# A change to a kernel

A Trainium2 kernel in raw Bass. Each change is traced through the code before it is run; then its result is given, and at the end why.

## The inputs

From the reference program:

~~~python
D_MODEL = 1024
BATCH = 1
SEQ = 256
DEPTH = 2
N_MIXERS = 3
D_FF = 2816
RMS_EPS = 1e-6
S5_WIDTH = D_MODEL
S5_GROUP = 16
S5_GROUPS = S5_WIDTH // S5_GROUP
S5_STATE = 64
S5_CHUNK = 128
S5_DT_MIN = 1e-3
S5_DT_MAX = 1e-1
SB_HEAD_DIM = 64
SB_HEADS = D_MODEL // SB_HEAD_DIM
SB_BLOCK = 128
LRU_WIDTH = D_MODEL
LRU_BLOCK_WIDTH = 256
LRU_BLOCKS = LRU_WIDTH // LRU_BLOCK_WIDTH
LRU_CONV = 4
LRU_C = 8.0
N_S5 = len(range(0, DEPTH, N_MIXERS))
N_SB = len(range(1, DEPTH, N_MIXERS))
N_LRU = len(range(2, DEPTH, N_MIXERS))
kernel_name = "hybrid_s5_stickbreak_rglru_macaron"
~~~

The reference program's inputs, by name, type and shape:

~~~text
x: float32 [1, 256, 1024]
ffn1_norm: float32 [2, 1024]
ffn1_w_in: float32 [2, 1024, 5632]
ffn1_w_out: float32 [2, 2816, 1024]
mix_norm: float32 [2, 1024]
ffn2_norm: float32 [2, 1024]
ffn2_w_in: float32 [2, 1024, 5632]
ffn2_w_out: float32 [2, 2816, 1024]
final_norm: float32 [1024]
s5_w_in: float32 [1, 1024, 1024]
s5_lam_re: float32 [1, 64, 64]
s5_lam_im: float32 [1, 64, 64]
s5_log_dt: float32 [1, 64]
s5_b_re: float32 [1, 64, 64, 16]
s5_b_im: float32 [1, 64, 64, 16]
s5_c_re: float32 [1, 64, 16, 64]
s5_c_im: float32 [1, 64, 16, 64]
s5_d: float32 [1, 1024]
s5_w_out: float32 [1, 1024, 2048]
sb_w_qkv: float32 [1, 1024, 3072]
sb_w_out: float32 [1, 1024, 1024]
lru_w_in: float32 [0, 1024, 2048]
lru_conv_w: float32 [0, 4, 1024]
lru_conv_b: float32 [0, 1024]
lru_w_a: float32 [0, 4, 256, 256]
lru_b_a: float32 [0, 4, 256]
lru_w_x: float32 [0, 4, 256, 256]
lru_b_x: float32 [0, 4, 256]
lru_lambda: float32 [0, 1024]
lru_w_out: float32 [0, 1024, 1024]
~~~

## The kernel

This version passes the check below. Parts that the changes do not touch are left out, as marked.

~~~python
import math
from contextlib import ExitStack
import concourse.bass as bass
from concourse import mybir
F32, F32R, BF16, I32 = mybir.dt.float32, mybir.dt.float32r, mybir.dt.bfloat16, mybir.dt.int32
ALU = mybir.AluOpType
ACT = mybir.ActivationFunctionType
P = 128
SEQ = 256
D = 1024
DF = 2816
KB = D // P
NF = DF // P
EPS = 1e-6
RAW = 3
RING = 4
FFN_UNITS = 3 * NF
S5_IN, S5_OUT = KB, 2 * KB
FFN_BASE = [0, FFN_UNITS + S5_IN + S5_OUT]
S5_BASE = FFN_UNITS
FFN_BASE += [FFN_BASE[1] + FFN_UNITS]
ATT_BASE = FFN_BASE[2] + FFN_UNITS
FFN_BASE += [ATT_BASE + 4 * KB]
UNITS = FFN_BASE[3] + FFN_UNITS
BODY = 4
TURNS = (NF - 2) // BODY
assert (NF - 2) % BODY == 0 and (3 * BODY) % RAW == 0 and (3 * BODY) % RING == 0
GROUP, STATE = 16, 64
PAIRS = 32
CH = 2 * GROUP
STEPS = 4
CHUNKS = SEQ // STEPS
QUARTERS = 4
QP = PAIRS // QUARTERS
HEAD = 64
NEG = -1e30
TWO_PI = 2 * math.pi
C1 = 6.28125
C2 = 2029 / 1048576
C3 = TWO_PI - C1 - C2
def gate_unit(base, f):
    return base + 3 * f - 1
def trunk(nc, x_in, gains, wstream, lam_re, lam_im, log_dt, b_re, b_im, c_re, c_im, skip, out):
    with ExitStack() as ctx:
        def sb(name, shape, dt=F32):
            return ctx.enter_context(nc.sbuf_tensor(name, shape, dt))
        def sem(name):
            return ctx.enter_context(nc.semaphore(name))
# ... lines 49 to 62 left out
        ident = sb("ident", [P, P])
        par = sb("par", [P, 20, PAIRS])
        par_i = sb("par_i", [P, PAIRS], I32)
        skip_col = sb("skip_col", [P, PAIRS])
        arena = sb("arena", [P, 26 * 1024])
        with nc.sbuf_tensor("low_part", [P, 4096], F32) as low:
# ... lines 69 to 72 left out
        toep = arena[:, 4096:8192].rearrange("p (a s) -> p a s", a=PAIRS)
        state_out = arena[:, 8192:16384].rearrange("p (r a s) -> p r a s", r=2, a=PAIRS)
        b_pow = arena[:, 16384:24576].rearrange("p (r a s) -> p r a s", r=2, a=PAIRS)
        c_zero = arena[:, 24576:26624].rearrange("p (r a s) -> p r a s", r=2, a=PAIRS)
        b_raw = arena[:, 0:1024].rearrange("p (r a h) -> p r a h", r=2, a=PAIRS)
        c_raw = arena[:, 1024:2048].rearrange("p (r a h) -> p r a h", r=2, a=PAIRS)
        prep_tmp = arena[:, 2048:4096].rearrange("p (r a s) -> p r a s", r=2, a=PAIRS)
        rot = arena[:, 16384:20480].rearrange("p (r a c) -> p r a c", r=2, a=PAIRS)
        rho = arena[:, 20480:22528].rearrange("p (a c) -> p a c", a=PAIRS)
        u = arena[:, 22528:24576].rearrange("p (a c) -> p a c", a=PAIRS)
        rot_tmp = arena[:, 24576:26624].rearrange("p (r a c) -> p r a c", r=2, a=PAIRS)
        skip_tmp = arena[:, 16384:20480].rearrange("p (a s) -> p a s", a=PAIRS)
        state = arena[:, 24576:25600].rearrange("p (k a c) -> p k a c", k=2, a=QP)
        pool_tmp = arena[:, 25600:26624].rearrange("p (k a c) -> p k a c", k=2, a=QP)
        mod = tmp[:, :, :, :].rearrange("p a b t -> p (a b t)").rearrange("p (k n) -> p k n", k=4)
# ... lines 88 to 102 left out
        acc = ctx.enter_context(nc.psum_tensor("acc", [P, 4, 512], F32))
        gu = ctx.enter_context(nc.psum_tensor("gu", [P, 2, 512], F32))
        mx = ctx.enter_context(nc.psum_tensor("mx", [P, 2, 512], F32))
# ... lines 106 to 108 left out
        gain_loaded, s5_loaded = sem("gain_loaded"), sem("s5_loaded")
# ... lines 110 to 114 left out
        gu_scaled, silu_ready, h_ready = sem("gu_scaled"), sem("silu_ready"), sem("h_ready")
        hhi_ready, hlo_ready = sem("hhi_ready"), sem("hlo_ready")
        const_ready, eps_ready = sem("const_ready"), sem("eps_ready")
        par_dve, par_act = sem("par_dve"), sem("par_act")
        matrices_ready, turned, kernels_done = sem("matrices_ready"), sem("turned"), sem("kernels_done")
        prep_dve, prep_act = sem("prep_dve"), sem("prep_act")
        rot_ready = sem("rot_ready")
# ... lines 122 to 134 left out
        def z_of(q):
            return u[:, QP * q:QP * (q + 1), :].rearrange("p a c -> p (a c)").rearrange(
                "p (j i h) -> p j i h", j=STEPS, i=4)
        def turned_z(q):
            return (gu, mx)[q // 2][:, q % 2, :].rearrange("p (j t c) -> p t c j", j=STEPS, t=2)
        def diagonal(t):
            return bass.AP(t.tensor, t.offset, [list(t.ap[0]), [256, 2], [1, P]])
        block = ctx.enter_context(nc.Block())
        def slot(ring, unit):
            return unit % ring
        @block.sync
        def _(sp):
            def load(unit, s, turn):
                if turn is not None:
                    sp.wait_ge(lo_ready, turn)
                sp.dma_start(raw[:, s, :], wstream[unit] if isinstance(unit, int)
                             else wstream[bass.ds(unit, 1)].rearrange("a p n -> (a p) n")).then_inc(raw_in[s], 16)
            for s in range(RAW):
                load(s, s, None)
                if s < 2:
                    sp.dma_start(x[:, 4 * s:4 * s + 4, :], x_in[:, 4 * s:4 * s + 4, :]).then_inc(x_loaded[s], 16)
            turns = UNITS // RAW
            with sp.Fori(1, turns) as i:
                for s in range(RAW):
                    load(RAW * i + s, s, RAW * i + (s - RAW + 1))
            for unit in range(RAW * turns, UNITS):
                load(unit, slot(RAW, unit), unit - RAW + 1)
            for d in range(KB):
                sp.wait_ge(y_ready, d + 1)
                sp.dma_start(out[:, d, :], g_out[:, d, :]).then_inc(stored, 16)
            sp.wait_ge(stored, 16 * KB)
        @block.scalar
        def _(act):
            def split_hi(unit, s_raw, s_ring, known=None):
                act.wait_ge(raw_in[s_raw], 16 * (known if known is not None else unit // RAW + 1))
                if not isinstance(unit, int) or unit >= RING:
                    act.wait_ge(unit_done, unit - RING + 1)
                act.activation(w_hi[:, s_ring, :], raw[:, s_raw, :], ACT.Copy).then_inc(hi_ready, 1)
            def split_after(done):
                if done + RING < UNITS:
                    n = done + RING
                    split_hi(n, n % RAW, n % RING)
            def silu(n, f):
                act.wait_ge(gu_scaled, NF * n + f + 1)
                act.activation(tmp[:, f % 2, 2, :], tmp[:, f % 2, 0, :], ACT.Silu).then_inc(silu_ready, 1)
            def round_h(n, f):
                act.wait_ge(h_ready, NF * n + f + 1)
                act.activation(h_hi[:, f % 2, :], tmp[:, f % 2, 3, :], ACT.Copy).then_inc(hhi_ready, 1)
# ... lines 183 to 190 left out
            def ffn_first(n, norm_index):
                root(norm_index)
                split_after(FFN_BASE[n])
                silu(n, 0)
                split_after(FFN_BASE[n] + 1)
                round_h(n, 0)
            def ffn_second(n):
                g = gate_unit(FFN_BASE[n], 1)
                split_after(g)
                silu(n, 1)
                split_after(g + 1)
                round_h(n, 1)
                split_after(g + 2)
            def ffn_turn(n, i):
                base = FFN_BASE[n]
                for m in range(BODY):
                    g0 = gate_unit(base, 2 + m)
                    f0 = NF * n + 2 + m
                    for k in range(3):
# ... lines 210 to 222 left out
                        act.activation(w_hi[:, n0 % RING, :], raw[:, n0 % RAW, :],
                                       ACT.Copy).then_inc(hi_ready, 1)
            def ffn_loop(n, first, last):
                with act.Fori(first, last) as i:
                    ffn_turn(n, i)
            def norm_block(n, d):
                if n == 0:
                    act.wait_ge(x_loaded[d // 4], 16)
                    act.wait_ge(gain_loaded, 16)
                else:
                    act.wait_ge(x_ready, KB * (n - 1) + d + 1)
                act.activation(g_hi[:, d, :], x[:, d, :], ACT.Copy,
                               scale=gain[:, n, d:d + 1]).then_inc(ghi_ready, 1)
                if d == 0:
                    if n:
                        act.wait_ge(sum_ready, n)
                    act.activation(ssq[:, :], x[:, d, :], ACT.Square).then_inc(sq_ready, 1)
                else:
                    if d >= 3:
                        act.wait_ge(sq_added, (KB - 1) * n + d - 2)
                    act.activation(tmp[:, d % 2, 0, :], x[:, d, :], ACT.Square).then_inc(sq_ready, 1)
            def norm(n):
                for d in range(KB):
                    norm_block(n, d)
            def s5_parameters():
                pr = lambda k: par[:, k, :]
                act.wait_ge(s5_loaded, 16 * 9)
                act.activation(pr(3), pr(2), ACT.Exp).then_inc(par_act, 1)
                act.wait_ge(par_dve, 1)
                act.activation(pr(6), pr(4), ACT.Exp).then_inc(par_act, 1)
                act.wait_ge(par_dve, 2)
                act.activation(pr(9), pr(7), ACT.Sin).then_inc(par_act, 1)
                act.activation(pr(10), pr(8), ACT.Sin).then_inc(par_act, 1)
            def s5_prepare():
                for k in range(1, 16, 2):
                    act.wait_ge(turned, k + 1)
                    act.activation(state_in[k // 8][:, 4 * (k % 8):4 * (k % 8) + 4, :],
                                   mx[:, 1, :].rearrange("p (a s) -> p a s", a=4), ACT.Copy).then_inc(prep_act, 1)
            def s5_mixer():
                b = S5_BASE
# ... lines 263 to 265 left out
                def gelu(q):
                    act.wait_ge(y_done, q + 1)
                    act.activation(z_of(q), acc[:, q, :].rearrange("p (i j h) -> p j i h", i=4, j=STEPS),
                                   ACT.Gelu_apprx_tanh).then_inc(z_ready, 1)
                def round_z(q):
                    act.wait_ge(z_turned, q + 1)
                    act.activation(m_hi[:, 2 * q:2 * q + 2, :].rearrange("p t (c j) -> p t c j", j=STEPS),
                                   turned_z(q), ACT.Copy).then_inc(m_hi_ready, 2)
# ... lines 274 to 340 left out
            def last_squares():
                for d in range(KB):
                    act.wait_ge(x_ready, 5 * KB + d + 1)
                    act.activation(squares_out[:, d, :], x[:, d, :], ACT.Square).then_inc(sq_ready, 1)
# ... lines 345 to 351 left out
            for unit in (2, 3):
                split_hi(unit, unit % RAW, unit % RING)
            ffn_first(0, 0)
            s5_parameters()
            ffn_second(0)
            ffn_loop(0, 0, PREP_TURN)
            s5_prepare()
            ffn_loop(0, PREP_TURN, TURNS)
            norm(1)
# ... lines 361 to 376 left out
        def _(dve):
            count = [0]
            def step(ins):
                count[0] += 1
                ins.then_inc(dve_step, 1)
                dve.wait_ge(dve_step, count[0])
            def split_lo(n):
                dve.wait_ge(hi_ready, n + 1)
                dve.tensor_tensor(w_lo[:, n % RING, :], raw[:, n % RAW, :], w_hi[:, n % RING, :].bitcast(F32),
                                  ALU.subtract).then_inc(lo_ready, 1)
            def split_after(done):
                if done + RING < UNITS:
                    split_lo(done + RING)
            def scale_gu(m, wait_units):
                dve.wait_ge(unit_done, wait_units)
                dve.tensor_tensor(tmp[:, m, 0:2, :], gu[:, m, :].rearrange("p (r t) -> p r t", r=2),
                                  rstd[:, :].unsqueeze(1).broadcast_to([P, 2, SEQ]), ALU.mult).then_inc(gu_scaled, 1)
# ... lines 394 to 401 left out
            def ffn_first(n, norm_index):
                root(norm_index)
                scale_gu(0, FFN_BASE[n] + 2)
                split_after(FFN_BASE[n])
                hidden(0, NF * n + 1)
                split_after(FFN_BASE[n] + 1)
            def ffn_second(n):
                g = gate_unit(FFN_BASE[n], 1)
                split_after(g)
                scale_gu(1, g + 2)
                split_after(g + 1)
                hidden(1, NF * n + 2)
                split_after(g + 2)
# ... lines 415 to 431 left out
            def ffn_loop(n, first, last):
                with dve.Fori(first, last) as i:
                    ffn_turn(n, i)
            def root(n):
                dve.wait_ge(root_ready, n + 1)
                dve.reciprocal(rstd[:, :], rstd[:, :]).then_inc(rstd_ready, 1)
                dve.wait_ge(rstd_ready, n + 1)
            def low_part(n, d):
                dve.wait_ge(ghi_ready, KB * n + d + 1)
                dve.scalar_tensor_tensor(g_lo[:, d, :], x[:, d, :], gain[:, n, d:d + 1], g_hi[:, d, :].bitcast(F32),
                                         ALU.mult, ALU.subtract).then_inc(g_ready, 1)
            def ffn_update(n, bank):
                if bank < 3:
                    dve.wait_ge(acc_ready, 3 * n + bank + 1)
                else:
                    dve.wait_ge(unit_done, FFN_BASE[n] + FFN_UNITS)
                two = x[:, 2 * bank:2 * bank + 2, :].rearrange("p k t -> p (k t)")
                dve.scalar_tensor_tensor(two, acc[:, bank, :], 0.5, two, ALU.mult, ALU.add).then_inc(x_ready, 2)
            def norm(n, layer):
                for bank in range(5):
                    if bank < 4:
                        ffn_update(layer, bank)
                    if bank:
                        dve.wait_ge(x_ready, KB * (n - 1) + 2 * bank)
                        low_part(n, 2 * bank - 2)
                        low_part(n, 2 * bank - 1)
            def s5_parameters():
                pr = lambda k: par[:, k, :]
                tt_ = lambda a, b_, c, op: dve.tensor_tensor(pr(a), pr(b_), pr(c), op)
                tt = lambda *o: step(tt_(*o))
                dve.wait_ge(par_act, 1)
                tt(4, 0, 3, ALU.mult)
                tt_(5, 1, 3, ALU.mult).then_inc(par_dve, 1)
                dve.wait_ge(par_dve, 1)
                step(dve.tensor_scalar(par_i[:, :], pr(5), 1 / TWO_PI, None, ALU.mult))
                step(dve.tensor_copy(pr(11), par_i[:, :]))
                step(dve.scalar_tensor_tensor(pr(7), pr(11), -C1, pr(5), ALU.mult, ALU.add))
                step(dve.scalar_tensor_tensor(pr(7), pr(11), -C2, pr(7), ALU.mult, ALU.add))
                step(dve.scalar_tensor_tensor(pr(7), pr(11), -C3, pr(7), ALU.mult, ALU.add))
                step(dve.tensor_scalar(pr(7), pr(7), 0.5, None, ALU.mult))
                step(dve.scalar_tensor_tensor(pr(8), pr(7), -1.0, pr(7), ALU.mult, ALU.max))
                dve.tensor_scalar(pr(8), pr(8), -1.0, math.pi / 2, ALU.mult, ALU.add).then_inc(par_dve, 1)
                dve.wait_ge(par_dve, 2)
                dve.wait_ge(par_act, 4)
                step(dve.scalar_tensor_tensor(pr(13), pr(9), 2.0, pr(10), ALU.mult, ALU.mult))
                tt(11, 9, 9, ALU.mult)
                step(dve.tensor_scalar(pr(12), pr(11), -2.0, 1.0, ALU.mult, ALU.add))
                tt(14, 6, 12, ALU.mult)
                tt(15, 6, 13, ALU.mult)
                tt(3, 0, 0, ALU.mult)
                tt(4, 1, 1, ALU.mult)
                tt(3, 3, 4, ALU.add)
                step(dve.reciprocal(pr(3), pr(3)))
                step(dve.tensor_scalar(pr(5), pr(14), -1.0, None, ALU.add))
                tt(7, 5, 0, ALU.mult)
                tt(8, 15, 1, ALU.mult)
                tt(9, 15, 0, ALU.mult)
                tt(10, 5, 1, ALU.mult)
                tt(7, 7, 8, ALU.add)
                tt(9, 9, 10, ALU.subtract)
                tt(16, 7, 3, ALU.mult)
                tt(17, 9, 3, ALU.mult)
                for _ in range(2):
                    tt(7, 12, 12, ALU.mult)
                    tt(8, 13, 13, ALU.mult)
                    step(dve.scalar_tensor_tensor(pr(9), pr(12), 2.0, pr(13), ALU.mult, ALU.mult))
                    tt(12, 7, 8, ALU.subtract)
                    step(dve.tensor_copy(pr(13), pr(9)))
                tt(18, 6, 6, ALU.mult)
                tt_(19, 18, 18, ALU.mult).then_inc(par_dve, 1)
            def s5_prepare():
                for k in range(0, 16, 2):
                    dve.wait_ge(turned, k + 1)
                    dve.tensor_copy(state_in[k // 8][:, 4 * (k % 8):4 * (k % 8) + 4, :],
                                    mx[:, 0, :].rearrange("p (a s) -> p a s", a=4)).then_inc(prep_dve, 1)
                for k in range(8):
                    dve.wait_ge(kernels_done, k + 1)
                    src = mx[0:CH, k % 2, :].rearrange("p (a s) -> p a s", a=4)
                    for j in range(STEPS):
                        last = dve.tensor_copy(toep[CH * j:CH * (j + 1), 4 * k:4 * k + 4, CH * j:P],
                                               src[:, :, 0:P - CH * j])
                    last.then_inc(prep_dve, 1)
            def s5_scale_u(q):
                dve.wait_ge(unit_done, S5_BASE + 2 * q + 2)
                if q == 0:
                    dve.wait_ge(rot_ready, 1)
                for j in range(STEPS):
                    for i in range(4):
                        src = acc[CH * i:CH * (i + 1), q, :].rearrange("p (t c j) -> p t c j", t=2, j=STEPS)[:, :, :, j]
                        r = rstd[CH * i:CH * (i + 1), :].rearrange("p (c j) -> p c j", j=STEPS)[:, :, j]
                        dst = u[CH * j:CH * (j + 1), QP * q:QP * (q + 1), :].rearrange(
                            "p (t i) c -> p t i c", t=2)[:, :, i, :]
                        last = dve.tensor_tensor(dst, src, r.unsqueeze(1).broadcast_to([CH, 2, CHUNKS]), ALU.mult)
                last.then_inc(u_ready, 1)
# ... lines 526 to 599 left out
            def attention():
# ... lines 601 to 646 left out
                for cb in range(KB):
                    dve.wait_ge(unit_done, b + 3 * KB + cb + 1)
                    dve.tensor_tensor(x[:, cb, :], x[:, cb, :], gu[:, cb % 2, 0:SEQ], ALU.add).then_inc(x_ready, 1)
                    if cb:
                        low_part(5, cb - 1)
# ... lines 652 to 660 left out
            split_lo(2)
            split_lo(3)
            ffn_first(0, 0)
            s5_parameters()
            ffn_second(0)
            ffn_loop(0, 0, PREP_TURN)
            s5_prepare()
# ... lines 668 to 690 left out
        def _(pe):
# ... lines 692 to 724 left out
            def ffn_first(n, norm_index):
                if n:
                    pe.wait_ge(gu_scaled, NF * n - 1)
                if n == 1:
                    pe.wait_ge(mix_read, KB - 1)
                if n == 3:
                    pe.wait_ge(x_ready, 5 * KB - 1)
                two_units(gu[:, 0, :], FFN_BASE[n], g_ready, KB * norm_index, g_hi, g_lo)
                squares(norm_index)
            def ffn_second(n):
                g = gate_unit(FFN_BASE[n], 1)
                if n:
                    pe.wait_ge(gu_scaled, NF * n)
                if n == 1:
                    pe.wait_ge(mix_read, KB)
                if n == 3:
                    pe.wait_ge(x_ready, 5 * KB)
                pe.wait_ge(lo_ready, g + 1)
                column_unit(gu[:, 1, 0:SEQ], g % RING)
                pe.wait_ge(lo_ready, g + 2)
                column_unit(gu[:, 1, SEQ:2 * SEQ], (g + 1) % RING)
                pe.wait_ge(lo_ready, g + 3)
                pe.wait_ge(hlo_ready, NF * n + 1)
                down_unit((g + 2) % RING, 0, first=True)
            def ffn_loop(n, first, last):
                base = FFN_BASE[n]
                with pe.Fori(first, last) as i:
                    for m in range(BODY):
                        g0 = gate_unit(base, 2 + m)
                        f0 = NF * n + 2 + m
                        pe.wait_ge(gu_scaled, BODY * i + (f0 - 1))
                        pe.wait_ge(lo_ready, 3 * BODY * i + (g0 + 1))
                        column_unit(gu[:, m % 2, 0:SEQ], g0 % RING)
                        pe.wait_ge(lo_ready, 3 * BODY * i + (g0 + 2))
                        column_unit(gu[:, m % 2, SEQ:2 * SEQ], (g0 + 1) % RING)
                        pe.wait_ge(lo_ready, 3 * BODY * i + (g0 + 3))
                        pe.wait_ge(hlo_ready, BODY * i + f0)
                        down_unit((g0 + 2) % RING, (m + 1) % 2)
# ... lines 763 to 767 left out
            def s5_prepare():
                pe.wait_ge(matrices_ready, 1)
                pe.wait_ge(const_ready, 1)
                for k in range(16):
                    if k >= 2:
                        pe.wait_ge((prep_dve, prep_act)[k % 2], k // 2)
                    for a in range(4):
                        mm = pe.transpose(mx[:, k % 2, P * a:P * (a + 1)], b_pow[:, k // 8, 4 * (k % 8) + a, :],
                                          ident[:, :])
                    mm.then_inc(turned, 1)
                for k in range(8):
                    if k == 0:
                        pe.wait_ge(prep_dve, 8)
                    elif k == 1:
                        pe.wait_ge(prep_act, 8)
                    else:
                        pe.wait_ge(prep_dve, 8 + k - 1)
                    for a in range(4):
                        pair = 4 * k + a
                        for r in range(2):
                            pe.matmul(mx[0:CH, k % 2, P * a:P * a + CH], b_pow[:, r, pair, 3 * CH:4 * CH],
                                      c_zero[:, r, pair, :], start=r == 0, stop=r == 1)
                        for r in range(2):
                            mm = pe.matmul(mx[0:CH, k % 2, P * a + CH:P * (a + 1)], b_pow[:, r, pair, 3 * CH:4 * CH],
                                           state_out[:, r, pair, 0:3 * CH], start=r == 0, stop=r == 1)
                    mm.then_inc(kernels_done, 1)
            def s5_inflow(q):
                pe.wait_ge(u_ready, q + 1)
                if q >= 2:
                    pe.wait_ge(inflow_read, q - 1)
                bank = (gu, mx)[q % 2]
                for a in range(QP):
                    for r in range(2):
                        mm = pe.matmul(bank[:, r, CHUNKS * a:CHUNKS * (a + 1)], state_in[r][:, QP * q + a, :],
                                       u[:, QP * q + a, :], start=True, stop=True)
                mm.then_inc(inflow_done, 1)
                for a in range(QP):
                    pe.matmul(y_of(q, a), u[:, QP * q + a, :], toep[:, QP * q + a, :],
                              start=a % 4 == 0, stop=False, skip_group_check=True)
            def y_of(q, a):
                rows = slice(CHUNKS * (a // 4), CHUNKS * (a // 4 + 1))
                return acc[rows, q, P * (a % 4):P * (a % 4 + 1)]
# ... lines 810 to 825 left out
                def project(k):
                    pe.wait_ge(lo_ready, b + k + 1)
                    column_unit(acc[:, k // 2, SEQ * (k % 2):SEQ * (k % 2 + 1)], (b + k) % RING)
# ... lines 829 to 969 left out
        def _(pool):
            count = [0]
            def step(ins):
                count[0] += 1
                ins.then_inc(pool_step, 1)
                pool.wait_ge(pool_step, count[0])
            def norm(n):
                for d in range(1, KB):
                    pool.wait_ge(sq_ready, KB * n + d + 1)
                    if d > 1:
                        pool.wait_ge(sq_added, (KB - 1) * n + d - 1)
                    pool.tensor_tensor(ssq[:, :], ssq[:, :], tmp[:, d % 2, 0, :], ALU.add).then_inc(sq_added, 1)
                pool.wait_ge(sq_added, (KB - 1) * (n + 1))
                pool.sem_inc(ssq_ready, 1)
            def halves(fn):
                for g2 in range(2):
                    fn(slice(STATE * g2, STATE * (g2 + 1)), slice(GROUP * g2, GROUP * (g2 + 1)))
            def times(dst_re, dst_im, re, im, l_re, l_im, t, conj):
                tt = pool.tensor_tensor
                step(tt(t[0], re, l_re, ALU.mult))
                step(tt(t[1], im, l_im, ALU.mult))
                step(tt(dst_re, t[0], t[1], ALU.add if conj else ALU.subtract))
                step(tt(t[0], im, l_re, ALU.mult))
                step(tt(t[1], re, l_im, ALU.mult))
                step(tt(dst_im, t[0], t[1], ALU.subtract if conj else ALU.add))
            def s5_matrices():
                pool.wait_ge(s5_loaded, 16 * 9)
                pool.wait_ge(par_dve, 3)
                wide = lambda k, n: par[:, k, :].unsqueeze(2).broadcast_to([P, PAIRS, n])
                t = [prep_tmp[:, r, :, 0:GROUP] for r in range(2)]
                base_b = [b_pow[:, r, :, 3 * CH:4 * CH] for r in range(2)]
                for r in range(2):
                    step(pool.tensor_tensor(t[0], b_raw[:, r], wide(16, GROUP), ALU.mult))
                    step(pool.tensor_tensor(t[1], b_raw[:, 1 - r], wide(17, GROUP), ALU.mult))
                    halves(lambda rows, cols: step(pool.tensor_tensor(
                        base_b[r][rows, :, cols], t[0][rows], t[1][rows], (ALU.subtract, ALU.add)[r])))
                    halves(lambda rows, cols: step(pool.tensor_scalar(
                        c_zero[rows, r, :, cols], c_raw[rows, r], (1.0, -1.0)[r], None, ALU.mult)))
                t = [prep_tmp[:, r] for r in range(2)]
                l_re, l_im = wide(14, CH), wide(15, CH)
                for j in (2, 1, 0):
                    blk = [[b_pow[:, r, :, CH * k:CH * (k + 1)] for r in range(2)] for k in (j, j + 1)]
                    times(*blk[0], *blk[1], l_re, l_im, t, False)
                for j in range(STEPS):
                    dst = [state_out[:, r, :, CH * j:CH * (j + 1)] for r in range(2)]
                    src = [state_out[:, r, :, CH * (j - 1):CH * j] if j else c_zero[:, r] for r in range(2)]
                    times(*dst, *src, l_re, l_im, t, True)
            def s5_tables():
                pool.wait_ge(prep_dve, 16)
                pool.wait_ge(prep_act, 8)
                wide = lambda k, n: par[:, k, :].unsqueeze(2).broadcast_to([P, PAIRS, n])
                step(pool.tensor_tensor(skip_tmp, ident[:, :].unsqueeze(1).broadcast_to([P, PAIRS, P]),
                                        skip_col[:, :].unsqueeze(2).broadcast_to([P, PAIRS, P]), ALU.mult))
                step(pool.tensor_tensor(toep, toep, skip_tmp, ALU.add))
                step(pool.memset(rot[:, 0, :, 0:1], 1.0))
                step(pool.memset(rot[:, 1, :, 0:1], 0.0))
                step(pool.tensor_scalar(rho, par[:, 19, :].unsqueeze(2).broadcast_to([P, PAIRS, CHUNKS]), 1.0, None,
                                        ALU.mult))
                step(pool.memset(rho[:, :, 0:1], 0.0))
                n = 1
                while n < CHUNKS:
                    t = [rot_tmp[:, r, :, 0:n] for r in range(2)]
                    times(rot[:, 0, :, n:2 * n], rot[:, 1, :, n:2 * n], rot[:, 0, :, 0:n], rot[:, 1, :, 0:n],
                          wide(12, n), wide(13, n), t, False)
                    n *= 2
                    if n < CHUNKS:
                        t = [rot_tmp[:, r, :, 0] for r in range(2)]
                        s_ = rot_tmp[:, 0, :, 1]
                        step(pool.tensor_tensor(t[0], par[:, 12, :], par[:, 12, :], ALU.mult))
                        step(pool.tensor_tensor(t[1], par[:, 13, :], par[:, 13, :], ALU.mult))
                        step(pool.tensor_tensor(s_, par[:, 12, :], par[:, 13, :], ALU.mult))
                        step(pool.tensor_tensor(par[:, 12, :], t[0], t[1], ALU.subtract))
                        step(pool.tensor_scalar(par[:, 13, :], s_, 2.0, None, ALU.mult))
            def s5_imaginary(q):
# ... lines 1044 to 1050 left out
                pool.tensor_tensor(state[:, 1, :, 1:CHUNKS], pool_tmp[:, 0, :, 0:CHUNKS - 1],
                                   pool_tmp[:, 1, :, 0:CHUNKS - 1], ALU.add).then_inc(imag_ready, 1)
                pool.wait_ge(imag_ready, q + 1)
            def attention_masks():
                pool.wait_ge(x_ready, 2 * KB)
                step(pool.memset(nones, -1.0))
                step(pool.memset(keep, 1.0))
                step(pool.memset(big, 0.0))
                step(pool.affine_select(out=ntri, in_=nones, compare_op=ALU.is_ge, fill=0.0, base=0,
                                        pattern=[[-1, P]], channel_multiplier=1))
                step(pool.affine_select(out=keep, in_=keep, compare_op=ALU.is_gt, fill=0.0, base=0,
                                        pattern=[[1, P]], channel_multiplier=-1))
                step(pool.affine_select(out=big, in_=big, compare_op=ALU.is_gt, fill=NEG, base=0,
                                        pattern=[[1, P]], channel_multiplier=-1))
                step(pool.tensor_copy(ident_b, ident[:, :]))
                pool.tensor_copy(big_b, big).then_inc(att_const, 1)
            step(pool.memset(ident[:, :], 0.0))
            step(pool.affine_select(out=ident[:, :], in_=ident[:, :], compare_op=ALU.not_equal, fill=1.0, base=0,
                                    pattern=[[-1, P]], channel_multiplier=1))
            pool.memset(ones[:, :], 1.0).then_inc(const_ready, 1)
            norm(0)
            for dst, src in ((par[:, 0, :], lam_re), (par[:, 1, :], lam_im),
                             (par[0:STATE, 2, :], log_dt[0:1, :].broadcast_to([STATE, PAIRS])),
                             (par[STATE:P, 2, :], log_dt[1:2, :].broadcast_to([STATE, PAIRS])),
                             (b_raw[:, 0], b_re), (b_raw[:, 1], b_im), (c_raw[:, 0], c_re), (c_raw[:, 1], c_im),
                             (skip_col[:, :], skip)):
                pool.dma_start(dst, src).then_inc(s5_loaded, 16)
            step(pool.memset(b_pow[:, :, :, 3 * CH:4 * CH], 0.0))
            step(pool.memset(c_zero, 0.0))
            step(pool.memset(toep, 0.0))
            s5_matrices()
            pool.sem_inc(matrices_ready, 1)
            s5_tables()
# ... lines 1084 to 1089 left out
            attention_masks()
            for n in (3, 4, 5):
                norm(n)
PREP_TURN = 4
def lay_out(a):
    import numpy as np
    stream = np.empty((UNITS, P, D), np.float32)
    at = [0]
    def put(block):
        stream[at[0]] = block
        at[0] += 1
    def columns(w, c):
        put(w[:, P * c:P * (c + 1)].reshape(KB, P, P).transpose(1, 0, 2).reshape(P, D))
    def ffn(w_in, w_out):
        for f in range(NF):
            columns(w_in, f)
            columns(w_in, NF + f)
            if f:
                put(w_out[P * (f - 1):P * f])
        put(w_out[P * (NF - 1):])
    ffn(a["ffn1_w_in"][0], a["ffn1_w_out"][0])
    for c in range(KB):
        columns(a["s5_w_in"][0], c)
    for c in range(KB):
        columns(a["s5_w_out"][0], c)
        columns(a["s5_w_out"][0], KB + c)
    ffn(a["ffn2_w_in"][0], a["ffn2_w_out"][0])
    ffn(a["ffn1_w_in"][1], a["ffn1_w_out"][1])
    qkv = a["sb_w_qkv"][0]
    for k in range(KB):
        put(qkv[P * k:P * (k + 1), 2 * D:])
    for c in range(KB):
        columns(qkv, c)
        columns(qkv, KB + c)
    for c in range(KB):
        columns(a["sb_w_out"][0], c)
    ffn(a["ffn2_w_in"][1], a["ffn2_w_out"][1])
    def block_vector(g):
        return g.reshape(KB, P).T
    def states(m):
        m = m.reshape(PAIRS, 2, STATE, *m.shape[2:])
        return m.transpose(1, 2, 0, *range(3, m.ndim)).reshape(P, PAIRS, *m.shape[3:])
    gains = np.stack([block_vector(g) for g in (
        a["ffn1_norm"][0], a["mix_norm"][0], a["ffn2_norm"][0], a["ffn1_norm"][1], a["mix_norm"][1],
        a["ffn2_norm"][1], a["final_norm"])], axis=1)
    return {
        "x_in": a["x"][0].T.reshape(KB, P, SEQ).transpose(1, 0, 2),
        "gains": gains,
        "wstream": stream,
        "lam_re": states(a["s5_lam_re"][0]),
        "lam_im": states(a["s5_lam_im"][0]),
        "log_dt": a["s5_log_dt"][0].reshape(PAIRS, 2).T,
        "b_re": states(a["s5_b_re"][0]),
        "b_im": states(a["s5_b_im"][0]),
        "c_re": states(a["s5_c_re"][0].transpose(0, 2, 1)),
        "c_im": states(a["s5_c_im"][0].transpose(0, 2, 1)),
        "skip": np.concatenate([a["s5_d"][0].reshape(PAIRS, CH).T] * STEPS),
    }
def kernel(**inputs):
# ... lines 1149 to 1153 left out
    for name, a in lay_out({k: np.asarray(v) for k, v in inputs.items()}).items():
        a = np.ascontiguousarray(a)
        arrays[f"{name}_dram"] = a
        args.append(nc.dram_tensor(f"{name}_dram", a.shape, mybir.dt.from_np(a.dtype), kind="ExternalInput").ap())
    out = nc.dram_tensor("out_dram", (P, KB, SEQ), F32, kind="ExternalOutput").ap()
# ... lines 1159 to 1162 left out
~~~

## The check

Each version is built for the chip and then run in the instruction-level simulator with its race detector on. The run must end, and the outputs must be finite and agree with the reference within bounds. A version can fail by a data race, a semaphore race, a deadlock, NaN or inf, wrong values, a read of memory that it has not written, or a refusal by the build. The simulator fills memory that was never written with NaN and refuses most reads of bytes that still belong to an earlier tile.

## Change 1, to the kernel above

~~~diff
--- before.py
+++ after.py
@@ -76,12 +76,14 @@
         c_zero = arena[:, 24576:26624].rearrange("p (r a s) -> p r a s", r=2, a=PAIRS)
         b_raw = arena[:, 0:1024].rearrange("p (r a h) -> p r a h", r=2, a=PAIRS)
         c_raw = arena[:, 1024:2048].rearrange("p (r a h) -> p r a h", r=2, a=PAIRS)
-        prep_tmp = arena[:, 2048:4096].rearrange("p (r a s) -> p r a s", r=2, a=PAIRS)
+        prep_tmp = [low[:, 2048 * k:2048 * k + 2048].rearrange("p (a j h) -> p a j h", a=PAIRS, j=STEPS)
+                    for k in range(2)]
+        powers = arena[:, 2048:2560].rearrange("p (w r a k) -> p w r a k", w=2, r=2, a=PAIRS)
+        skip_diag = arena[0:CH, 2560:3584].rearrange("p (a c) -> p a c", a=PAIRS)
         rot = arena[:, 16384:20480].rearrange("p (r a c) -> p r a c", r=2, a=PAIRS)
         rho = arena[:, 20480:22528].rearrange("p (a c) -> p a c", a=PAIRS)
         u = arena[:, 22528:24576].rearrange("p (a c) -> p a c", a=PAIRS)
         rot_tmp = arena[:, 24576:26624].rearrange("p (r a c) -> p r a c", r=2, a=PAIRS)
-        skip_tmp = arena[:, 16384:20480].rearrange("p (a s) -> p a s", a=PAIRS)
         state = arena[:, 24576:25600].rearrange("p (k a c) -> p k a c", k=2, a=QP)
         pool_tmp = arena[:, 25600:26624].rearrange("p (k a c) -> p k a c", k=2, a=QP)
         mod = tmp[:, :, :, :].rearrange("p a b t -> p (a b t)").rearrange("p (k n) -> p k n", k=4)
@@ -115,7 +117,7 @@
         gu_scaled, silu_ready, h_ready = sem("gu_scaled"), sem("silu_ready"), sem("h_ready")
         hhi_ready, hlo_ready = sem("hhi_ready"), sem("hlo_ready")
         const_ready, eps_ready = sem("const_ready"), sem("eps_ready")
-        par_dve, par_act = sem("par_dve"), sem("par_act")
+        par_ready, par_act = sem("par_ready"), sem("par_act")
         matrices_ready, turned, kernels_done = sem("matrices_ready"), sem("turned"), sem("kernels_done")
         prep_dve, prep_act = sem("prep_dve"), sem("prep_act")
         rot_ready = sem("rot_ready")
@@ -153,6 +155,12 @@
                 load(s, s, None)
                 if s < 2:
                     sp.dma_start(x[:, 4 * s:4 * s + 4, :], x_in[:, 4 * s:4 * s + 4, :]).then_inc(x_loaded[s], 16)
+            for dst, src in ((par[:, 0, :], lam_re), (par[:, 1, :], lam_im),
+                             (par[0:STATE, 2, :], log_dt[0:1, :].broadcast_to([STATE, PAIRS])),
+                             (par[STATE:P, 2, :], log_dt[1:2, :].broadcast_to([STATE, PAIRS])),
+                             (b_raw[:, 0], b_re), (b_raw[:, 1], b_im), (c_raw[:, 0], c_re), (c_raw[:, 1], c_im),
+                             (skip_col[:, :], skip)):
+                sp.dma_start(dst, src).then_inc(s5_loaded, 16)
             turns = UNITS // RAW
             with sp.Fori(1, turns) as i:
                 for s in range(RAW):
@@ -244,14 +252,18 @@
             def norm(n):
                 for d in range(KB):
                     norm_block(n, d)
-            def s5_parameters():
+            def s5_time_steps():
                 pr = lambda k: par[:, k, :]
                 act.wait_ge(s5_loaded, 16 * 9)
                 act.activation(pr(3), pr(2), ACT.Exp).then_inc(par_act, 1)
-                act.wait_ge(par_dve, 1)
+            def s5_exponentials():
+                pr = lambda k: par[:, k, :]
+                act.wait_ge(par_ready, 1)
                 act.activation(pr(6), pr(4), ACT.Exp).then_inc(par_act, 1)
-                act.wait_ge(par_dve, 2)
+                act.wait_ge(par_ready, 2)
                 act.activation(pr(9), pr(7), ACT.Sin).then_inc(par_act, 1)
+                act.activation(pr(8), pr(7), ACT.Abs).then_inc(par_act, 1)
+                act.wait_ge(par_ready, 3)
                 act.activation(pr(10), pr(8), ACT.Sin).then_inc(par_act, 1)
             def s5_prepare():
                 for k in range(1, 16, 2):
@@ -352,8 +364,9 @@
             for unit in (2, 3):
                 split_hi(unit, unit % RAW, unit % RING)
             ffn_first(0, 0)
-            s5_parameters()
+            s5_time_steps()
             ffn_second(0)
+            s5_exponentials()
             ffn_loop(0, 0, PREP_TURN)
             s5_prepare()
             ffn_loop(0, PREP_TURN, TURNS)
@@ -455,55 +468,13 @@
                         dve.wait_ge(x_ready, KB * (n - 1) + 2 * bank)
                         low_part(n, 2 * bank - 2)
                         low_part(n, 2 * bank - 1)
-            def s5_parameters():
-                pr = lambda k: par[:, k, :]
-                tt_ = lambda a, b_, c, op: dve.tensor_tensor(pr(a), pr(b_), pr(c), op)
-                tt = lambda *o: step(tt_(*o))
-                dve.wait_ge(par_act, 1)
-                tt(4, 0, 3, ALU.mult)
-                tt_(5, 1, 3, ALU.mult).then_inc(par_dve, 1)
-                dve.wait_ge(par_dve, 1)
-                step(dve.tensor_scalar(par_i[:, :], pr(5), 1 / TWO_PI, None, ALU.mult))
-                step(dve.tensor_copy(pr(11), par_i[:, :]))
-                step(dve.scalar_tensor_tensor(pr(7), pr(11), -C1, pr(5), ALU.mult, ALU.add))
-                step(dve.scalar_tensor_tensor(pr(7), pr(11), -C2, pr(7), ALU.mult, ALU.add))
-                step(dve.scalar_tensor_tensor(pr(7), pr(11), -C3, pr(7), ALU.mult, ALU.add))
-                step(dve.tensor_scalar(pr(7), pr(7), 0.5, None, ALU.mult))
-                step(dve.scalar_tensor_tensor(pr(8), pr(7), -1.0, pr(7), ALU.mult, ALU.max))
-                dve.tensor_scalar(pr(8), pr(8), -1.0, math.pi / 2, ALU.mult, ALU.add).then_inc(par_dve, 1)
-                dve.wait_ge(par_dve, 2)
-                dve.wait_ge(par_act, 4)
-                step(dve.scalar_tensor_tensor(pr(13), pr(9), 2.0, pr(10), ALU.mult, ALU.mult))
-                tt(11, 9, 9, ALU.mult)
-                step(dve.tensor_scalar(pr(12), pr(11), -2.0, 1.0, ALU.mult, ALU.add))
-                tt(14, 6, 12, ALU.mult)
-                tt(15, 6, 13, ALU.mult)
-                tt(3, 0, 0, ALU.mult)
-                tt(4, 1, 1, ALU.mult)
-                tt(3, 3, 4, ALU.add)
-                step(dve.reciprocal(pr(3), pr(3)))
-                step(dve.tensor_scalar(pr(5), pr(14), -1.0, None, ALU.add))
-                tt(7, 5, 0, ALU.mult)
-                tt(8, 15, 1, ALU.mult)
-                tt(9, 15, 0, ALU.mult)
-                tt(10, 5, 1, ALU.mult)
-                tt(7, 7, 8, ALU.add)
-                tt(9, 9, 10, ALU.subtract)
-                tt(16, 7, 3, ALU.mult)
-                tt(17, 9, 3, ALU.mult)
-                for _ in range(2):
-                    tt(7, 12, 12, ALU.mult)
-                    tt(8, 13, 13, ALU.mult)
-                    step(dve.scalar_tensor_tensor(pr(9), pr(12), 2.0, pr(13), ALU.mult, ALU.mult))
-                    tt(12, 7, 8, ALU.subtract)
-                    step(dve.tensor_copy(pr(13), pr(9)))
-                tt(18, 6, 6, ALU.mult)
-                tt_(19, 18, 18, ALU.mult).then_inc(par_dve, 1)
             def s5_prepare():
-                for k in range(0, 16, 2):
+                def copy_turned(k):
                     dve.wait_ge(turned, k + 1)
                     dve.tensor_copy(state_in[k // 8][:, 4 * (k % 8):4 * (k % 8) + 4, :],
                                     mx[:, 0, :].rearrange("p (a s) -> p a s", a=4)).then_inc(prep_dve, 1)
+                for k in range(0, 8, 2):
+                    copy_turned(k)
                 for k in range(8):
                     dve.wait_ge(kernels_done, k + 1)
                     src = mx[0:CH, k % 2, :].rearrange("p (a s) -> p a s", a=4)
@@ -511,6 +482,8 @@
                         last = dve.tensor_copy(toep[CH * j:CH * (j + 1), 4 * k:4 * k + 4, CH * j:P],
                                                src[:, :, 0:P - CH * j])
                     last.then_inc(prep_dve, 1)
+                for k in range(8, 16, 2):
+                    copy_turned(k)
             def s5_scale_u(q):
                 dve.wait_ge(unit_done, S5_BASE + 2 * q + 2)
                 if q == 0:
@@ -661,7 +634,6 @@
             split_lo(2)
             split_lo(3)
             ffn_first(0, 0)
-            s5_parameters()
             ffn_second(0)
             ffn_loop(0, 0, PREP_TURN)
             s5_prepare()
@@ -768,29 +740,43 @@
             def s5_prepare():
                 pe.wait_ge(matrices_ready, 1)
                 pe.wait_ge(const_ready, 1)
-                for k in range(16):
-                    if k >= 2:
-                        pe.wait_ge((prep_dve, prep_act)[k % 2], k // 2)
+                def turn(k):
                     for a in range(4):
                         mm = pe.transpose(mx[:, k % 2, P * a:P * (a + 1)], b_pow[:, k // 8, 4 * (k % 8) + a, :],
                                           ident[:, :])
                     mm.then_inc(turned, 1)
                 for k in range(8):
-                    if k == 0:
-                        pe.wait_ge(prep_dve, 8)
-                    elif k == 1:
-                        pe.wait_ge(prep_act, 8)
+                    if k >= 2:
+                        pe.wait_ge((prep_dve, prep_act)[k % 2], k // 2)
+                    turn(k)
+                for k in range(8):
+                    if k == 1:
+                        pe.wait_ge(prep_act, 4)
                     else:
-                        pe.wait_ge(prep_dve, 8 + k - 1)
+                        pe.wait_ge(prep_dve, 4 + max(k - 1, 0))
                     for a in range(4):
                         pair = 4 * k + a
                         for r in range(2):
                             pe.matmul(mx[0:CH, k % 2, P * a:P * a + CH], b_pow[:, r, pair, 3 * CH:4 * CH],
-                                      c_zero[:, r, pair, :], start=r == 0, stop=r == 1)
+                                      c_zero[:, r, pair, :], start=r == 0, stop=False, skip_group_check=True)
                         for r in range(2):
-                            mm = pe.matmul(mx[0:CH, k % 2, P * a + CH:P * (a + 1)], b_pow[:, r, pair, 3 * CH:4 * CH],
-                                           state_out[:, r, pair, 0:3 * CH], start=r == 0, stop=r == 1)
+                            pe.matmul(mx[0:CH, k % 2, P * a + CH:P * (a + 1)], b_pow[:, r, pair, 3 * CH:4 * CH],
+                                      state_out[:, r, pair, 0:3 * CH], start=r == 0, stop=r == 1,
+                                      skip_group_check=True)
+                    mm = pe.matmul(mx[0:CH, k % 2, :].rearrange("p (a s) -> p a s", a=4)[:, :, 0:CH],
+                                   ident[0:CH, 0:CH], skip_diag[:, 4 * k:4 * k + 4, :], start=False, stop=True,
+                                   skip_group_check=True)
                     mm.then_inc(kernels_done, 1)
+                for k in range(8, 16):
+                    if k == 8:
+                        pe.wait_ge(prep_dve, 11)
+                    elif k % 2 == 0:
+                        pe.wait_ge(prep_dve, 8 + k // 2)
+                    elif k == 9:
+                        pe.wait_ge(prep_dve, 12)
+                    else:
+                        pe.wait_ge(prep_act, k // 2)
+                    turn(k)
             def s5_inflow(q):
                 pe.wait_ge(u_ready, q + 1)
                 if q >= 2:
@@ -992,35 +978,75 @@
                 step(tt(t[0], im, l_re, ALU.mult))
                 step(tt(t[1], re, l_im, ALU.mult))
                 step(tt(dst_im, t[0], t[1], ALU.subtract if conj else ALU.add))
+            def s5_parameters():
+                pr = lambda k: par[:, k, :]
+                tt_ = lambda a, b_, c, op: pool.tensor_tensor(pr(a), pr(b_), pr(c), op)
+                tt = lambda *o: step(tt_(*o))
+                pool.wait_ge(par_act, 1)
+                tt(4, 0, 3, ALU.mult)
+                tt_(5, 1, 3, ALU.mult).then_inc(par_ready, 1)
+                pool.wait_ge(par_ready, 1)
+                step(pool.tensor_scalar(par_i[:, :], pr(5), 1 / TWO_PI, None, ALU.mult))
+                step(pool.tensor_copy(pr(11), par_i[:, :]))
+                for k, c in enumerate((C1, C2, C3)):
+                    step(pool.tensor_scalar(pr(7), pr(11), c, None, ALU.mult))
+                    tt(5, 5, 7, ALU.subtract)
+                pool.tensor_scalar(pr(7), pr(5), 0.5, None, ALU.mult).then_inc(par_ready, 1)
+                pool.wait_ge(par_act, 4)
+                pool.tensor_scalar(pr(8), pr(8), -1.0, math.pi / 2, ALU.mult, ALU.add).then_inc(par_ready, 1)
+                pool.wait_ge(par_ready, 3)
+                pool.wait_ge(par_act, 5)
+                tt(13, 9, 10, ALU.mult)
+                step(pool.tensor_scalar(pr(13), pr(13), 2.0, None, ALU.mult))
+                tt(11, 9, 9, ALU.mult)
+                step(pool.tensor_scalar(pr(12), pr(11), -2.0, 1.0, ALU.mult, ALU.add))
+                tt(14, 6, 12, ALU.mult)
+                tt(15, 6, 13, ALU.mult)
+                tt(3, 0, 0, ALU.mult)
+                tt(4, 1, 1, ALU.mult)
+                tt(3, 3, 4, ALU.add)
+                step(pool.tensor_scalar(pr(5), pr(14), -1.0, None, ALU.add))
+                t = [pr(7), pr(8)]
+                times(pr(16), pr(17), pr(5), pr(15), pr(0), pr(1), t, True)
+                step(pool.tensor_scalar(pr(3), pr(3), -1.0, None, ALU.pow))
+                tt(16, 16, 3, ALU.mult)
+                tt(17, 17, 3, ALU.mult)
+                for w, k, at, first in ((0, 16, STEPS - 1, -1), (1, 14, 0, 1)):
+                    for r in range(2):
+                        step(pool.tensor_copy(powers[:, w, r, :, at], pr(k + r)))
+                    for _ in range(STEPS - 1):
+                        src, dst = ([powers[:, w, r, :, j] for r in range(2)] for j in (at, at + first))
+                        times(*dst, *src, pr(14), pr(15), t, False)
+                        at += first
+                for _ in range(2):
+                    tt(7, 12, 12, ALU.mult)
+                    tt(8, 13, 13, ALU.mult)
+                    tt(9, 12, 13, ALU.mult)
+                    tt(12, 7, 8, ALU.subtract)
+                    step(pool.tensor_scalar(pr(13), pr(9), 2.0, None, ALU.mult))
+                tt(18, 6, 6, ALU.mult)
+                tt(19, 18, 18, ALU.mult)
             def s5_matrices():
-                pool.wait_ge(s5_loaded, 16 * 9)
-                pool.wait_ge(par_dve, 3)
-                wide = lambda k, n: par[:, k, :].unsqueeze(2).broadcast_to([P, PAIRS, n])
-                t = [prep_tmp[:, r, :, 0:GROUP] for r in range(2)]
-                base_b = [b_pow[:, r, :, 3 * CH:4 * CH] for r in range(2)]
+                tt = pool.tensor_tensor
+                each = lambda raw_: raw_.unsqueeze(2).broadcast_to([P, PAIRS, STEPS, GROUP])
+                power = lambda w, r: powers[:, w, r].unsqueeze(3).broadcast_to([P, PAIRS, STEPS, GROUP])
+                step(pool.tensor_scalar(c_raw[:, 1], c_raw[:, 1], -1.0, None, ALU.mult))
                 for r in range(2):
-                    step(pool.tensor_tensor(t[0], b_raw[:, r], wide(16, GROUP), ALU.mult))
-                    step(pool.tensor_tensor(t[1], b_raw[:, 1 - r], wide(17, GROUP), ALU.mult))
-                    halves(lambda rows, cols: step(pool.tensor_tensor(
-                        base_b[r][rows, :, cols], t[0][rows], t[1][rows], (ALU.subtract, ALU.add)[r])))
-                    halves(lambda rows, cols: step(pool.tensor_scalar(
-                        c_zero[rows, r, :, cols], c_raw[rows, r], (1.0, -1.0)[r], None, ALU.mult)))
-                t = [prep_tmp[:, r] for r in range(2)]
-                l_re, l_im = wide(14, CH), wide(15, CH)
-                for j in (2, 1, 0):
-                    blk = [[b_pow[:, r, :, CH * k:CH * (k + 1)] for r in range(2)] for k in (j, j + 1)]
-                    times(*blk[0], *blk[1], l_re, l_im, t, False)
-                for j in range(STEPS):
-                    dst = [state_out[:, r, :, CH * j:CH * (j + 1)] for r in range(2)]
-                    src = [state_out[:, r, :, CH * (j - 1):CH * j] if j else c_zero[:, r] for r in range(2)]
-                    times(*dst, *src, l_re, l_im, t, True)
+                    halves(lambda rows, cols: step(pool.tensor_copy(c_zero[rows, r, :, cols], c_raw[rows, r])))
+                for w, src, dst in ((0, b_raw, b_pow), (1, c_raw, state_out)):
+                    dst = dst.rearrange("p r a (j c) -> p r a j c", j=STEPS)
+                    for r in range(2):
+                        step(tt(prep_tmp[0], each(src[:, r]), power(w, 0), ALU.mult))
+                        step(tt(prep_tmp[1], each(src[:, 1 - r]), power(w, 1), ALU.mult))
+                        op = (ALU.subtract, ALU.add)[(r + w) % 2]
+                        halves(lambda rows, cols: step(tt(dst[rows, r, :, :, cols], prep_tmp[0][rows],
+                                                          prep_tmp[1][rows], op)))
+                step(pool.tensor_tensor(skip_diag, ident[0:CH, 0:CH].unsqueeze(1).broadcast_to([CH, PAIRS, CH]),
+                                        skip_col[0:CH, :].unsqueeze(2).broadcast_to([CH, PAIRS, CH]), ALU.mult))
             def s5_tables():
                 pool.wait_ge(prep_dve, 16)
                 pool.wait_ge(prep_act, 8)
                 wide = lambda k, n: par[:, k, :].unsqueeze(2).broadcast_to([P, PAIRS, n])
-                step(pool.tensor_tensor(skip_tmp, ident[:, :].unsqueeze(1).broadcast_to([P, PAIRS, P]),
-                                        skip_col[:, :].unsqueeze(2).broadcast_to([P, PAIRS, P]), ALU.mult))
-                step(pool.tensor_tensor(toep, toep, skip_tmp, ALU.add))
                 step(pool.memset(rot[:, 0, :, 0:1], 1.0))
                 step(pool.memset(rot[:, 1, :, 0:1], 0.0))
                 step(pool.tensor_scalar(rho, par[:, 19, :].unsqueeze(2).broadcast_to([P, PAIRS, CHUNKS]), 1.0, None,
@@ -1069,15 +1095,11 @@
                                     pattern=[[-1, P]], channel_multiplier=1))
             pool.memset(ones[:, :], 1.0).then_inc(const_ready, 1)
             norm(0)
-            for dst, src in ((par[:, 0, :], lam_re), (par[:, 1, :], lam_im),
-                             (par[0:STATE, 2, :], log_dt[0:1, :].broadcast_to([STATE, PAIRS])),
-                             (par[STATE:P, 2, :], log_dt[1:2, :].broadcast_to([STATE, PAIRS])),
-                             (b_raw[:, 0], b_re), (b_raw[:, 1], b_im), (c_raw[:, 0], c_re), (c_raw[:, 1], c_im),
-                             (skip_col[:, :], skip)):
-                pool.dma_start(dst, src).then_inc(s5_loaded, 16)
-            step(pool.memset(b_pow[:, :, :, 3 * CH:4 * CH], 0.0))
-            step(pool.memset(c_zero, 0.0))
-            step(pool.memset(toep, 0.0))
+            s5_parameters()
+            pool.memset(b_pow, 0.0)
+            pool.memset(c_zero, 0.0)
+            pool.memset(toep, 0.0)
+            step(pool.memset(state_out, 0.0))
             s5_matrices()
             pool.sem_inc(matrices_ready, 1)
             s5_tables()
@@ -1090,7 +1112,7 @@
             attention_masks()
             for n in (3, 4, 5):
                 norm(n)
-PREP_TURN = 4
+PREP_TURN = 2
 def lay_out(a):
     import numpy as np
     stream = np.empty((UNITS, P, D), np.float32)
~~~

### Trace

1. The diff, in order.
 - Views: `prep_tmp` becomes two [P,32,4,16] views of `low`. `powers` is arena 2048:2560, `skip_diag` is arena[0:32, 2560:3584], and `skip_tmp` goes.
 - `par_dve` is replaced by `par_ready`.
 - The nine S5 parameter DMAs move from the gpsimd queue to sync, still `s5_loaded` to 144.
 - ScalarE: parameters split into `s5_time_steps` and `s5_exponentials`, with a new `ACT.Abs`.
 - VectorE: `s5_parameters` removed; `s5_prepare` order is 4 turned copies, 8 kernel copies, 4 turned copies.
 - TensorE: 8 transposes, 8 kernel groups with an added identity × `skip_diag` matmul, 8 transposes, new waits.
 - GpSimd: `s5_parameters` added, `s5_matrices` rewritten on `powers`, `toep + skip_tmp` removed, memsets widened.
 - `PREP_TURN` goes from 4 to 2.

2. Sizes. `powers` is 2·2·32·4 = 512 columns, so 2048:2560 fits. `skip_diag` is 32·32 = 1024 columns, so 2560:3584 fits, clear of `b_raw`/`c_raw` (0:2048) and `toep` (4096 on). Each `prep_tmp[k]` is 32·4·16 = 2048 columns, filling `low` exactly. What else uses `low`, and where `state_in` lies, is in left-out lines; no verdict rests on it.

3. Can the parameter handshake stall? ScalarE increments `par_act` in order: Exp 1, Exp 2, Sin 3, Abs 4, Sin 5. GpSimd waits 1, issues `tt_(5, 1, 3, ALU.mult).then_inc(par_ready, 1)` giving 1, then pr(7) giving 2, waits `par_act` 4, rewrites pr(8) giving 3, then waits 5. ScalarE waits 1, 2, 3 at the matching places. There is no cycle. Only GpSimd increments `par_ready`, in order.

4. Are parameter columns overwritten under a reader? Once ScalarE has read them, GpSimd reuses pr(4), pr(7) and pr(8) as scratch only after `pool.wait_ge(par_act, 5)`, when every ScalarE read is complete. The inputs pr(0), pr(1), `b_raw`, `c_raw` and `skip_col` are covered through ScalarE's `s5_loaded` 144 wait before `par_act` 1. That chain holds.

5. Algebra. `times(pr(16), pr(17), pr(5), pr(15), pr(0), pr(1), t, True)` gives 5·0+15·1 and 15·0−5·1, the old numerators; then both are multiplied by pr(3) to the −1. `powers` for w=0 starts at slot 3 and walks down; w=1 starts at slot 0 with lambda and walks up. In `s5_matrices`, w=0 uses subtract then add, and w=1 add then subtract, matching the old conj form once `c_raw[:, 1]` is negated. The values agree with the old ones.

6. Memsets: three lack a step, then `step(pool.memset(state_out, 0.0))`. Each Q7 core takes its own share in order, and the last one's completion needs all eight cores, so the earlier shares are done. Regions are disjoint. `halves` fills rows 0:64 with columns 0:16 and rows 64:128 with columns 16:32; the rest of `b_pow`, `c_zero` and `state_out` stays zero, all written before use.

7. Bank hand-over in `mx`. VectorE raises `prep_dve` to 4 (k=0,2,4,6), to 12 (kernels), to 16. ScalarE raises `prep_act` to 4, then 8.
 - Transpose 2 waits `prep_dve` 1, and 3 waits `prep_act` 1.
 - Kernel 0 waits `prep_dve` 4; kernel 1 waits `prep_act` 4. Kernel 2 waits 5, so kernel 0 is copied; kernel 7 waits 10, so kernel 5 is copied.
 - Turn 8 waits 11 (kernel 6 copied). Turn 9 waits 12 (kernel 7). Turn 10 waits 13 (copy 8). Turn 11 waits `prep_act` 5 (copy 9). Turn 15 waits 7 (copy 13).
 Each reuse follows its reader, and the final 16 and 8 meet `s5_tables`. No collision or deadlock appears here. `PREP_TURN` only moves the split between loops; TURNS is 5, so 2 is in range.

8. `skip_diag` is read by TensorE after `matrices_ready`, which follows its stepped write. `ident` is on partitions 0:32, f32 like the moving operand; output is 32 partitions × (4×32) columns in one bank. Operands are legal on the printed rules.

9. Does the added matmul accumulate? Per kernel k, one bank, output on partitions 0:32, one quadrant. By the Trainium skill's PSUM page, a first matmul with the start flag clears the written bits of the whole 2 KiB bank across the quadrants written, leaving data; a later matmul without it adds where the bit is set and overwrites where it is clear. By hand for k=0, bank `mx[:,0,:]`:
 - a=0, r=0, columns 0:32, start True: all bits cleared, then 0:32 set. r=1 adds.
 - a=0, r=0, columns 32:128, `start=r == 0` True again: all bits cleared, including 0:32, then 32:128 set. r=1 adds.
 - a=1: columns 128:160 start clears everything; columns 160:256 start clears again.
 - a=3: columns 384:416 start; then columns 416:512 start clears everything once more.
 At the end only 416:512 have set bits.
 - The added matmul, `start=False`, addresses columns 0:32, 128:160, 256:288, 384:416. All those bits are clear, so it overwrites with the skip diagonal.

10. Could some line keep those bits set? `stop=False` on the first group does nothing to bits, and `skip_group_check=True` only names a check. Nothing re-sets them between a=3's last start and the added matmul. The old code restarted safely because each region's pair was complete before the next start and nothing was added afterwards.

11. Is the bank-wide clear also relied upon by the passing code? `s5_inflow` writes `y_of(q, a)` with `start=a % 4 == 0`; a=1,2,3 have no start, over columns of `acc` that the projections already wrote. Those come out right only if the a=0 start cleared the whole bank. So the same rule that makes that code pass breaks the new sum.

12. Consequence. The lag-0 block, `b_pow` block 3 against `c_zero`, is lost for all 32 pairs. VectorE copies `src` into each `toep` diagonal block, so each j gets skip only, while lags 1 to 3 remain. Each S5 output misses its own-step contribution C·B̄·u. Everything stays finite, and no ordering rule is broken. The size depends on the drawn time steps (1e-3 to 1e-1) and the bound, neither fully visible; the missing term is structural rather than rounding.

13. Remaining places. `s5_tables` now builds no skip into `toep`, and nothing restores the block. The nine sync DMAs precede the weight loop and only delay it. The conversion through `par_i` is halved before Sin, keeping it in range. Rewriting `c_raw[:, 1]` happens after its load.

14. Weighing. The orderings traced close. The certain fault on every schedule is the skip matmul overwriting the lag-0 kernel because of the bank-wide clears. It should show as finite but wrong S5 outputs; the residual doubt is whether the term is large enough against the bound, or whether left-out uses of `low` bring another fault first.

Verdict before the run: it gives wrong values (chance of passing: 8 in 100).

### Result

The version was refused by the build.

~~~text
AssertionError: tensor_scalar on nc.gpsimd: op0=pow and op1=bypass must each be one of bypass, add, subtract, mult, max, min, is_equal, is_gt, is_ge, is_le, is_lt, the Pool engine's TENSOR_SCALAR op set (neuron-cc: NCC_IXCG966 "Instruction engine check failed (Pool)"; a bit-vector op pair is a Vector-engine-only form there, NCC_IBIR766). not_equal and the bit-vector ops run on nc.vector.tensor_scalar; divide, pow, mod and abs_max on neither engine's tensor_scalar
  line 1181, in kernel: trunk(nc, *args, out)
  line 955, in trunk: @block.gpsimd
  line 1098, in _: s5_parameters()
  line 1011, in s5_parameters: step(pool.tensor_scalar(pr(3), pr(3), -1.0, None, ALU.pow))
~~~

## Trying a fix

The build refuses `step(pool.tensor_scalar(pr(3), pr(3), -1.0, None, ALU.pow))`, line 1011, called from line 1098: with `op1=bypass`, `op0=pow` is outside the Pool TENSOR_SCALAR set, and the message allows `pow` on neither engine's `tensor_scalar`. The change set this off by moving `s5_parameters` to GpSimd and replacing `dve.reciprocal`. Its other printed Pool scalar operations are `mult` or `add`. A repair must supply 1/|lambda|² between the sum in pr(3) and `tt(16, 16, 3, ALU.mult)`; only that operation returns to VectorE, as the original used it, with a signal each way. Behind it waits the fault of step 9, which the refusal hid: later starts clear the bits of the lag-0 columns. One start per bank, at `a == 0 and r == 0`, lets the added skip matmul accumulate.

~~~diff
--- before.py
+++ after.py
@@ -119,4 +119,5 @@
         const_ready, eps_ready = sem("const_ready"), sem("eps_ready")
         par_ready, par_act = sem("par_ready"), sem("par_act")
+        par_inverse = sem("par_inverse")
         matrices_ready, turned, kernels_done = sem("matrices_ready"), sem("turned"), sem("kernels_done")
         prep_dve, prep_act = sem("prep_dve"), sem("prep_act")
@@ -636,4 +637,6 @@
             ffn_first(0, 0)
             ffn_second(0)
+            dve.wait_ge(par_ready, 4)
+            dve.reciprocal(par[:, 3, :], par[:, 3, :]).then_inc(par_inverse, 1)
             ffn_loop(0, 0, PREP_TURN)
             s5_prepare()
@@ -759,8 +762,9 @@
                         for r in range(2):
                             pe.matmul(mx[0:CH, k % 2, P * a:P * a + CH], b_pow[:, r, pair, 3 * CH:4 * CH],
-                                      c_zero[:, r, pair, :], start=r == 0, stop=False, skip_group_check=True)
+                                      c_zero[:, r, pair, :], start=a == 0 and r == 0, stop=False,
+                                      skip_group_check=True)
                         for r in range(2):
                             pe.matmul(mx[0:CH, k % 2, P * a + CH:P * (a + 1)], b_pow[:, r, pair, 3 * CH:4 * CH],
-                                      state_out[:, r, pair, 0:3 * CH], start=r == 0, stop=r == 1,
+                                      state_out[:, r, pair, 0:3 * CH], start=False, stop=r == 1,
                                       skip_group_check=True)
                     mm = pe.matmul(mx[0:CH, k % 2, :].rearrange("p (a s) -> p a s", a=4)[:, :, 0:CH],
@@ -1005,9 +1009,9 @@
                 tt(3, 0, 0, ALU.mult)
                 tt(4, 1, 1, ALU.mult)
-                tt(3, 3, 4, ALU.add)
+                tt_(3, 3, 4, ALU.add).then_inc(par_ready, 1)
                 step(pool.tensor_scalar(pr(5), pr(14), -1.0, None, ALU.add))
                 t = [pr(7), pr(8)]
                 times(pr(16), pr(17), pr(5), pr(15), pr(0), pr(1), t, True)
-                step(pool.tensor_scalar(pr(3), pr(3), -1.0, None, ALU.pow))
+                pool.wait_ge(par_inverse, 1)
                 tt(16, 16, 3, ALU.mult)
                 tt(17, 17, 3, ALU.mult)
~~~

VectorE waits for `par_ready` 4 after `ffn_second(0)`, whose signals ScalarE needs to reach `s5_exponentials`, so no cycle forms; GpSimd reads pr(3) only after `par_inverse` 1. Each kernel bank is cleared once, then every column is overwritten, added to, and joined by the skip term. New risks are the VectorE wait and the extra count on `par_ready`. The remaining doubt is the left-out uses of `low` and `state_in`, now touched earlier, and a further hidden refusal. Chance of passing: 77 in 100.

The patched version passed the check.

The pass confirms that the build accepts the patched version and that its outputs agree; it was not run on a chip. The refusal is cured. No run tested the start-flag hunk alone. VectorE now waits before `ffn_loop` for the angle work, though the sum needs only `pr(0)` and `pr(1)` and could be formed earlier. Two forecast phrases are false: the skip joins only the first 32 of each 128 columns, and GpSimd also reads pr(3) before the wait, as in `tt(4, 0, 3, ALU.mult)`. The forecast also rests on left-out lines: the other uses of `low` and the place of `state_in` are not printed.

## Why change 1 failed

The deciding rule comes from the build's own message: the op of a `tensor_scalar` on GpSimd must be in the Pool engine's set, whatever its algebra. The message rules out `pow` on VectorE's `tensor_scalar` too, so the same call there would not have been a cure. Before the change the inverse was `step(dve.reciprocal(pr(3), pr(3)))`, an instruction that VectorE has.

The start-flag hunk plays no part in the refusal. Its rule is the one of step 9, and before the change nothing in `s5_prepare` was added to a region after a later start in its bank.

The trace in hindsight. Step 5 went wrong. It recorded that the numerators "are multiplied by pr(3) to the −1" and checked only the algebra, taking it for granted that GpSimd has the operation. The diff showed `ALU.pow` as a new op beside a deleted `dve.reciprocal`, while the other Pool `tensor_scalar` calls printed use mult or add. Step 8 checked legality for the new matmul only, and step 14 then ranked a wrong-values fault first, although a build refusal precedes any run.

The fault of steps 9 to 12 follows from the PSUM rule but was never seen in a run: the failing version was not built, and the patched version no longer has it. The counts in steps 3 and 7 recount correctly.

To carry over. When arithmetic moves from VectorE to GpSimd, check the op of each `tensor_scalar` against the set of the engine that issues it, above all an op that replaces a deleted instruction such as `reciprocal`, before tracing values or PSUM bits.
